# A change to a kernel

A Trainium2 kernel in raw Bass. Each change is traced through the code before it is run; then its result is given, and at the end why.

## The inputs

From the reference program:

~~~python
D_MODEL = 2048
BATCH = 1
SEQ = 256
DEPTH = 2
N_META = 16
CONF_W = 1024
CONF_K = 31
SC_W = 1024
SC_K = 3
AB_SIZES = (CONF_W, CONF_W, SC_W, SC_W, SC_W)
AB_IN = sum(AB_SIZES)
GLA_HEADS = 4
GLA_DK = 128
GLA_DV = 256
GLA_QK = GLA_HEADS * GLA_DK
GLA_V = GLA_HEADS * GLA_DV
GLA_RANK = 16
GLA_GATE_NORM = 16.0
GLA_CHUNK = 64
GLA_SIZES = (GLA_QK, GLA_QK, GLA_V, GLA_V, GLA_RANK)
RW_HEADS = 16
RW_N = 64
RW_W = RW_HEADS * RW_N
RW_DECAY_RANK = 64
RW_A_RANK = 64
RW_G_RANK = 128
RW_SIZES = (RW_W, RW_W, RW_W, RW_DECAY_RANK, RW_A_RANK, RW_G_RANK)
GLA_COLS = sum(GLA_SIZES)
RW_COLS = sum(RW_SIZES)
CD_IN = GLA_COLS + RW_COLS
RW_GN_EPS = 64e-5
D_FF = 5632
FFN_K = 3
EPS = 1e-6
LN_EPS = 1e-5
N_EVEN = (DEPTH + 1) // 2
N_ODD = DEPTH // 2
_first_inputs = first_inputs
_narrow_inputs = first_inputs
DEPTH_2 = 1
BRANCH_WIDTH = 1024
N_BRANCH = 3
A_HEADS = 8
A_KEY = 128
A_VAL = BRANCH_WIDTH // A_HEADS
A_FDIM = A_HEADS * A_KEY
A_CHUNK = 64
B_HEADS = 8
B_CONV = 4
def setup_inputs(seed=0):
    out = dict(first_inputs(seed))
    for name, value in second_inputs(seed + 1).items():
        if name != "x":
            out[name + "_2"] = value
    return out
def setup_inputs(seed=0):
    import zlib
    import numpy as np
    out = dict(_drawn_inputs(seed))
    spreads = {}
    factors = {'ssd_d_2': 64.0}
    for name, (base, spread) in spreads.items():
        noise = np.random.default_rng([zlib.crc32(name.encode()), seed]).standard_normal(out[name].shape)
        drawn = base * np.exp(spread * noise) if base else spread * noise
        out[name] = jnp.asarray(drawn.astype(out[name].dtype))
    for name, factor in factors.items():
        out[name] = (out[name] * factor).astype(out[name].dtype)
    return out
~~~

## The kernel

This version passes the check below. Parts that the changes do not touch are left out, as marked.

~~~python
import numpy as np
import concourse.bass as bass
from concourse import mybir
F32 = mybir.dt.float32
F32R = mybir.dt.float32r
I32 = mybir.dt.int32
ALU = mybir.AluOpType
ACT = mybir.ActivationFunctionType
P = 128
D = 2048
DK = D // P
META, SEQ = 16, 256
T = META + SEQ
TILES = [(0, META), (META, P), (META + P, P)]
CW = 1024 // P
CONF_K, SC_K, FFN_K, CONV_K = 31, 3, 3, 4
D_FF = 5632
FF = D_FF // P
FH = FF // 2
# ... lines 20 to 32 left out
XBC = [8, 10, 0, 1, 2, 3, 9, 11, 4, 5, 6, 7]
# ... lines 34 to 41 left out
TWO = dict(dt=0, xbc=1, cz=13, f=21, q=29, i=37, bx=45, az=53, bz=61, mix=69)
# ... lines 43 to 69 left out
def plan(a):
    def tiles(ap, first, per, kt=DK):
        view = ap.rearrange("(k p) n -> p k n", p=P)[:, 0:kt, :]
        return [(kt, P, lambda i, u=u: columns(view, first, i, per, u)) for u in range(per)]
    ab, cd, w2 = a["ab_w_in"][0], a["cd_w_in"][0], a["w_in_2"][0]
    ph = {}
# ... lines 76 to 79 left out
    for half in (1, 0):
        jobs += [(CW, P, lambda i, half=half, u=u: abo[:, CW * half:CW * (half + 1), P * u:P * (u + 1)]) for u in range(DK)]
    ph["ab"] = Phase(1, jobs)
    def ffn(layer):
        for f in range(2):
            up = a["ffn_w_up"][layer]
            val, gate = tiles(up, f * FH * P, 2), tiles(up, D_FF + f * FH * P, 2)
# ... lines 87 to 99 left out
        return (DK, P, lambda i, c=c: cdv[:, :, c:c + P])
# ... lines 101 to 106 left out
    for half in range(2):
# ... lines 108 to 113 left out
        return (DK, P, lambda i, c=c: w2v[:, :, c:c + P])
# ... lines 115 to 119 left out
        jobs.append((CW, P, lambda i, u=u, n=n: wo[:, n * CW:(n + 1) * CW, u * P:(u + 1) * P]))
    ph["two"] = Phase(1, jobs)
# ... lines 122 to 130 left out
def build(nc, a, out):
    ph = plan(a)
    at = [(nc.sbuf_base + 63) // 64 * 64]
    def place(name, shape, dt=F32, offset=None):
        size = 4
        for s in shape[1:]:
            size *= s
        if offset is None:
            offset = at[0]
            at[0] += (size + 63) // 64 * 64
        return nc.alloc_sbuf_tensor_at(name, shape, dt, offset=offset), offset
    raw, _ = place("raw", [P, RING, PART, P])
    w_hi, _ = place("w_hi", [P, SLOTS, PART, P], F32R)
    w_lo, _ = place("w_lo", [P, SLOTS, PART, P], F32R)
    h, _ = place("h", [P, DK, T])
    x_off = (at[0] + 1023) // 1024 * 1024 + 320
    at[0] = x_off + 8 * DK * X_W + 64
    x_hi, _ = place("x_hi", [P, DK, X_W], F32R, x_off)
    x_lo, _ = place("x_lo", [P, DK, X_W], F32R, x_off + 4 * DK * X_W)
    work2, _ = place("work2", [P, 2 * DK * X_W], F32, x_off)
    xm_hi, _ = place("xm_hi", [P, DK, T], F32R, x_off)
    xm_lo, _ = place("xm_lo", [P, DK, T], F32R, x_off + 4 * DK * T)
    x2_hi, _ = place("x2_hi", [P, DK, SEQ], F32R, x_off)
    x2_lo, _ = place("x2_lo", [P, DK, SEQ], F32R, x_off + 4 * DK * SEQ)
    spare, _ = place("spare", [P, 2048], F32, x_off + 8 * DK * SEQ)
    lam_at, _ = place("lam_at", [P, 40])
    vec, _ = place("vec", [P, NROWS])
    ident, _ = place("ident", [P, P])
    ones, _ = place("ones", [P, P])
    pair_ones, _ = place("pair_ones", [P, P])
# ... lines 161 to 167 stand in the diff
    eps, _ = place("eps", [P, 5])
    omka, _ = place("omka", [P, CW])
    ommu, _ = place("ommu", [P, 26])
    half_w0, _ = place("half_w0", [P, CW])
    half_a0, _ = place("half_a0", [P, CW])
    dskip, _ = place("dskip", [P, CW])
    small, _ = place("small", [16, 4])
    side, _ = place("side", [P, 2048])
    eps_ones, _ = place("eps_ones", [P, P])
    at[0] = (at[0] + 703) // 1024 * 1024 + 320
    arena, arena_off = place("arena", [P, 20480])
# ... lines 179 to 185 stand in the diff
        for s in shape:
            n *= s
        v = buf[:, first:first + n]
        if len(shape) == 1:
            return v
        names = "abcd"[:len(shape)]
        return v.rearrange(f"p ({' '.join(names)}) -> p {' '.join(names)}", **dict(zip(names, shape)))
    def col(name, tile=0):
        first = VOFF[name]
        if isinstance(tile, int):
            return vec[:, first + tile:first + tile + 1]
        return vec[:, first:][:, bass.ds(tile, 1)]
    def cols(name, n, tile=0):
        return vec[:, VOFF[name] + tile:VOFF[name] + tile + n]
    sem = nc.alloc_semaphore
    loaded = [sem(f"loaded{r}") for r in range(RING)]
    rounded = sem("rounded")
    split = sem("split")
    multiplied = sem("multiplied")
    drained = [sem(f"drained{b}") for b in range(2)]
    met = sem("met")
    params_in, masks_made = sem("params_in"), sem("masks_made")
# ... lines 208 to 215 stand in the diff
    side_in = sem("side_in")
    seg_made = sem("seg_made")
    padded = sem("padded")
    out_turned, out_kept, out_stored = sem("out_turned"), [sem(f"out_kept{b}") for b in range(2)], sem("out_stored")
    zeroed = sem("zeroed")
    def trio(name):
        return sem(f"{name}_vector"), sem(f"{name}_scalar"), sem(f"{name}_tensor")
    def meet(eng, name):
        eng.drain().then_inc(met, 1)
        eng.wait_ge(met, 4 * MEETINGS[name])
    def part_early(pe):
        pe.drain().then_inc(met, 1)
    passed = sem("passed")
    def settle(eng):
        eng.sem_inc(passed, 1)
# ... lines 231 to 251 left out
    def split_part(dve, p, i, v, kt):
        j = p.base + v
        dve.wait_ge(rounded, i * len(p.parts) + (j + 1))
        nc.vector.tensor_tensor(w_lo[:, j % SLOTS, 0:kt], raw[:, j % RING, 0:kt],
                                w_hi[:, j % SLOTS, 0:kt].bitcast(F32), ALU.subtract).then_inc(split, 1)
    def run_phase(eng, p, work, prepare, last=False):
# ... lines 258 to 271 left out
    def result_ready(eng, p, i, u):
        eng.wait_ge(multiplied, i * len(p.parts) + (p.base + p.last[u] + 1 + SLOTS))
# ... lines 274 to 289 left out
    def bank(name, u):
        return (results[name][0] + u) % 2
    def bank_free(pe, name, i, u):
        first, per = results[name]
        pe.wait_ge(drained[bank(name, u)], i * (per // 2) + ((first + u) // 2 + 1))
    def result_out(eng, name, i, u):
        first, per = results[name]
        eng.wait_ge(drained[bank(name, u)], i * (per // 2) + ((first + u) // 2 + 2))
    def phases_out(eng, name):
        first = results[name][0]
        for b in range(2):
            eng.wait_ge(drained[b], (first - b + 1) // 2 + 1)
# ... lines 302 to 359 left out
    def tile_of(buf, first, i, per):
        if isinstance(i, int):
            return buf[:, first + per * i]
        return buf[:, first:][:, bass.ds(i * per, 1)].rearrange("p a t -> p (a t)")
    xn = view(arena, 0, DK, T)
    SQ_AT = {"ab_out": 13600, "down01": 16256, "cd_out": 6416, "down11": X0_AT + 2 * DK * SEQ, "out": 15400}
# ... lines 366 to 368 left out
    sq_made, sq_used, sq_summed = sem("sq_made"), [sem(f"sq_used{b}") for b in range(2)], sem("sq_summed")
    BEHIND = {"ab_out": 0, "down01": 1, "cd_out": 2, "down11": 3, "out": 4}
    def square_tile(act, name, i, u, per, c0):
        act.wait_ge(sq_used[u % 2], i * (per // 2) + (BEHIND[name] * (DK // 2) + u // 2 + 1))
        nc.scalar.activation(sq_tile[name][:, u % 2, c0:T], tile_of(h, u, i, per)[:, c0:T], ACT.Square).then_inc(sq_made, 1)
# ... lines 374 to 383 left out
    def two_squares(act, i, u):
        act.wait_ge(sq_used[u % 2], i + (BEHIND["down11"] * (DK // 2) + 1))
        x = tile_of(h, u, i, 2)[:, META:T]
# ... lines 387 to 393 stand in the diff
        total, squares = sq_sum["down11"], sq_tile["down11"]
        nc.gpsimd.memset(total, 0.0)
        nc.gpsimd.memset(gain_sum, 0.0)
# ... lines 397 to 403 left out
    def two_roots_tensor(pe):
        pe.wait_ge(sq_summed, BEHIND["down11"] + 1)
        total = sq_sum["down11"][:, META:T]
        nc.tensor.matmul(ps[:, 2, 0:SEQ], ones[:], gain_sum[:, META:T], start=True, stop=False)
        nc.tensor.matmul(ps[:, 2, 0:SEQ], eps_ones[:], total, start=False, stop=True).then_inc(norm_sum, 1)
        nc.tensor.matmul(ps[:, 3, 0:SEQ], ones[:], total, start=True, stop=True).then_inc(norm_sum, 1)
    def two_roots_scalar(act):
        for n in range(2):
            act.wait_ge(norm_sum, 5 + n)
            nc.scalar.activation(roots[:, n], ps[:, 2 + n, 0:SEQ], ACT.Ln, bias=eps[:, (4, 0)[n]:(4, 0)[n] + 1], scale=1.0 / D)
# ... lines 414 to 428 stand in the diff
            pe.wait_ge(sq_summed, BEHIND[behind] + 1)
            nc.tensor.matmul(ps[:, 2, 0:w], ones[:], sq_sum[behind][:, c0:T], start=True, stop=True).then_inc(norm_sum, 1)
            return
# ... lines 432 to 436 left out
    def norm_scalar(act, n, c0, split_out, behind=None, after=None, hi=x_hi):
# ... lines 438 to 444 left out
        nc.scalar.activation(ps[:, 3, 0:w], ps[:, 2, 0:w], ACT.Sqrt, bias=eps[:, 0:1], scale=1.0 / D).then_inc(norm_std, 1)
        for g in range(4) if split_out else ():
            t = slice(4 * g, 4 * g + 4)
            act.wait_ge(norm_xn, 4 * n + g + 1)
            nc.scalar.activation(hi[:, t, 0:w], xn[:, t, 0:w], ACT.Copy).then_inc(norm_hi[n], 1)
    def norm_vector(dve, n, c0, gain, to=None, hi=x_hi, lo=x_lo):
        w = T - c0
        def low(g):
            t = slice(4 * g, 4 * g + 4)
            dve.wait_ge(norm_hi[n], g + 1)
            nc.vector.tensor_tensor(lo[:, t, 0:w], xn[:, t, 0:w], hi[:, t, 0:w].bitcast(F32), ALU.subtract).then_inc(norm_lo[n], 1)
        dve.wait_ge(norm_std, n + 1)
# ... lines 457 to 473 left out
    def ffn_scalar(act, layer, f):
# ... lines 475 to 477 left out
        def high(i, s):
            act.wait_ge(hid_made, i * 2 + (n0 + s + 1))
            nc.scalar.activation(tile_of(hid_hi[layer], s, i, 2)[:, 0:w - c], f_hid[:, s, c:w], ACT.Copy).then_inc(hid_hi_made, 1)
# ... lines 481 to 494 left out
        def squares(i, u):
            if u % 2:
                result_out(act, name2, i, u // 2)
# ... lines 498 to 502 left out
    def ffn_vector(dve, layer, f):
# ... lines 504 to 506 left out
        def low(i, s):
            dve.wait_ge(hid_hi_made, i * 2 + (n0 + s + 1))
            nc.vector.tensor_tensor(tile_of(hid_lo[layer], s, i, 2)[:, 0:w - c], f_hid[:, s, c:w],
                                    tile_of(hid_hi[layer], s, i, 2)[:, 0:w - c].bitcast(F32), ALU.subtract).then_inc(hid_lo_made, 1)
        def work(i, u):
# ... lines 512 to 514 left out
            dst, acc = (f_gate if is_gate else f_val), ps[:, bank(name, u), 0:w]
            dve.wait_ge(hid_tap, i * 4 + (2 * n0 + u + 1))
            for back in (1, 2):
                mm = nc.vector.scalar_tensor_tensor(out=dst[:, s, back:w], in0=acc[:, 0:w - back],
                                                    scalar=ffn_tap(layer, f, 2 - back, is_gate, i, s),
                                                    in1=dst[:, s, back:w], op0=ALU.mult, op1=ALU.add)
                if back == 1:
                    dve.drain()
            mm.then_inc(drained[bank(name, u)], 1)
# ... lines 524 to 528 left out
                dve.drain()
                low(i, 1)
        run_phase(dve, p, work, split_part)
# ... lines 532 to 541 stand in the diff
            if u % 2:
                result_ready(dve, p2, i, u)
                t = tile_of(h, u // 2, i, 2)[:, META * layer:T]
                nc.vector.tensor_tensor(t, ps[:, bank(name2, u // 2), 0:T - META * layer], t, ALU.add).then_inc(drained[bank(name2, u // 2)], 1)
            if u == 3 and layer and f:
                dve.drain()
                low_input(i, 1)
        run_phase(dve, p2, add, split_part)
    def ffn_tensor(pe, layer, f):
        multiply_phase(pe, f"up{layer}{f}", T - TAIL * layer, None if f else norm_lo[2 * layer + 1])
        wide = T - META * layer
        name, half = f"down{layer}{f}", FH // 2
        p = ph[name]
        with pe.Fori(0, p.n) as i:
            for u, (kt, w, _) in enumerate(p.jobs):
# ... lines 557 to 560 left out
                multiply_job(pe, p, i, u, ps[:, bank(name, u // 2), 0:wide],
# ... lines 562 to 569 left out
    s_hi, s_lo = (nc.alloc_sbuf_tensor_at(f"s_{what}", [P, CW, T], F32R, offset=arena_off + 4 * first) for what, first in (("hi", 14416), ("lo", 16592)))
# ... lines 571 to 574 left out
    conv_made, s_made, s_hi_made, s_lo_made, a_lo_made = (sem(name) for name in ("conv_made", "s_made", "s_hi_made", "s_lo_made", "a_lo_made"))
    tap_made, tap_used = sem("tap_made"), sem("tap_used")
# ... lines 577 to 589 left out
    def ab_scalar(act):
        def work(u):
            kind_, t = ab_kind(u)
            acc, free = ps[:, bank("ab", u), 0:T], drained[bank("ab", u)]
# ... lines 594 to 603 left out
        def taps():
            first = 4 * (POOL_TILES[0] + 1) + 0.2
            step = (CONV_END - first) / (CONF_K * len(POOL_TILES))
            for n, tile in enumerate(POOL_TILES):
                for t in range(CONF_K):
                    yield first + (n * CONF_K + t) * step
                    src, wt, j = ab_a[:, tile, t:t + T], col("ab_conf_dw", t * CW + tile), n * (CONF_K - 1) + t - 1
                    if t == 0:
                        result_out(act, "ab", 0, 2 * tile + 1)
                        nc.scalar.activation(ab_conv[:, tile], src, ACT.Identity, scale=wt, bias=col("ab_conf_dw_b", tile)).then_inc(tap_made, 1)
# ... lines 614 to 644 left out
    def ab_vector(dve):
        def work(u):
            kind_, t = ab_kind(u)
            acc, free = ps[:, bank("ab", u), 0:T], drained[bank("ab", u)]
            if kind_ in "vx":
                result_ready(dve, ph["ab"], 0, u)
                result_out(dve, "ab", 0, u - 1)
                dst, by = (ab_a[:, t, CONF_K - 1:], ab_sig[:, t]) if kind_ == "v" else (ab_s[:, t, SC_K - 1:], ab_sc[:, t])
                nc.vector.tensor_tensor(dst, acc, by, ALU.mult).then_inc(free, 1)
# ... lines 654 to 657 left out
        def conv():
            first = 4 * (VECTOR_TILES[-1] + 1) + 0.2
            for t in range(CONF_K):
                yield first + t * (CONV_END - first) / CONF_K
                dve.drain()
                for tile in VECTOR_TILES:
                    wt, dst = col("ab_conf_dw", t * CW + tile), ab_conv[:, tile]
# ... lines 665 to 669 left out
        def shorts():
            for k in range(CW):
                dst = ab_sig[:, k]
# ... lines 673 to 682 left out
                nc.vector.tensor_tensor(ab_sb[:, k], ab_sb[:, k], dst, ALU.mult).then_inc(s_made, 1)
                yield short_at(k, SC_K + 1)
                dve.wait_ge(s_hi_made, k + 1)
                nc.vector.tensor_tensor(s_lo[:, k], ab_sb[:, k], s_hi[:, k].bitcast(F32), ALU.subtract).then_inc(s_lo_made, 1)
        def layer_norm():
# ... lines 688 to 691 left out
            nc.vector.tensor_tensor(ab_conv, ab_conv, mean, ALU.subtract).then_inc(ab_v, 1)
# ... lines 693 to 701 left out
            for half in range(2):
# ... lines 703 to 705 left out
                nc.vector.tensor_tensor(x_lo[:, t, 0:T], ab_conv[:, t], x_hi[:, t, 0:T].bitcast(F32), ALU.subtract).then_inc(a_lo_made, 1)
        weave(upto, conv(), shorts(), layer_norm())
        upto(len(ph["ab"].parts))
    def ab_tensor(pe):
        def operand(u, k):
# ... lines 711 to 717 left out
            if u == 0 and k % 4 == 0:
                pe.wait_ge(norm_lo[0], k // 4 + 1)
# ... lines 720 to 819 left out
    def gla_scalar(act):
# ... lines 821 to 825 left out
        nc.scalar.activation(g_e, g_e, ACT.Exp, scale=-1.0)
# ... lines 827 to 830 left out
        act.wait_ge(gla_v, GLA_V["summed"])
        done(nc.scalar.activation(g_x, g_cum, ACT.Exp, scale=1.0 / GLA_NORM))
        yield 12
        nc.scalar.activation(g_e, g_cum, ACT.Exp, scale=-1.0 / GLA_NORM)
# ... lines 835 to 838 left out
        done(nc.scalar.activation(g_end, g_end, ACT.Exp, scale=1.0 / GLA_NORM))
# ... lines 840 to 857 left out
        done(nc.scalar.activation(g_x, g_x, ACT.Exp, scale=-0.5))
    def gla_tensor(pe):
# ... lines 860 to 866 left out
        for hd, at in enumerate(HEAD_AT):
# ... lines 868 to 880 left out
            pe.wait_ge(gla_s, GLA_S[f"kept{hd}"])
# ... lines 882 to 908 left out
    class Lane:
        def __init__(self, n):
# ... lines 911 to 935 left out
            self.row_sem = sem(f"rw{n}_rows")
    lanes = [Lane(n) for n in range(2)]
    rws_s, RWS_S = sem("rws_scalar"), order("low")
# ... lines 939 to 965 left out
        L, mult, add, sub, n = lanes[lane_n], ALU.mult, ALU.add, ALU.subtract, META
# ... lines 967 to 1041 left out
        L, mult, add, sub, n = lanes[lane_n], ALU.mult, ALU.add, ALU.subtract, P
# ... lines 1043 to 1138 left out
            tensor("gate")
# ... lines 1140 to 1446 left out
    cd_hi, cd_lo, z_tap = sem("cd_hi"), sem("cd_lo"), sem("z_tap")
# ... lines 1448 to 1464 left out
    def cd_vector(dve):
        for g in range(2 + PAIRS_RW):
# ... lines 1467 to 1469 left out
            nc.vector.tensor_tensor(xm_lo[:, x, 0:CD_W], src, xm_hi[:, x, 0:CD_W].bitcast(F32), ALU.subtract).then_inc(cd_lo, 1)
    def what(u):
# ... lines 1472 to 1478 left out
    def mid_scalar(act):
        keep = {"k": 4, "q": 0, "v": 8}
        def work(u):
# ... lines 1482 to 1488 left out
            acc, free = ps[:, bank("mid", u), 0:T], drained[bank("mid", u)]
            if name == "glr":
                nc.scalar.activation(g_low, ps[0:META, bank("mid", u), 0:T], ACT.Copy).then_inc(free, 1)
# ... lines 1492 to 1503 left out
            else:
                nc.scalar.activation(zg[:, keep[name] + t], acc, ACT.Copy).then_inc(free, 1)
# ... lines 1506 to 1514 left out
    def mid_vector(dve):
        def work(u):
            name, t = what(u)
            acc, free = ps[:, bank("mid", u), :], drained[bank("mid", u)]
# ... lines 1519 to 1531 left out
    def mid_tensor(pe):
        def operand(u, k):
# ... lines 1534 to 1539 left out
            if u == 0 and k % 4 == 0:
                pe.wait_ge(norm_lo[2], k // 4 + 1)
# ... lines 1542 to 1545 left out
    S2 = SEQ
    TOKT = S2 // P
    HALF = [slice(0, 4), slice(4, 8)]
    SLOT = 2048
    def slot(n, *shape):
        buf, first = (arena, n * SLOT) if n < 10 else (spare, 0)
        return view(buf, first, *(shape or (CW, S2)))
    def log1p_vector(dve, e, s, s2, acc, step=lambda: None):
# ... lines 1554 to 1570 left out
    def kind(u):
        name = [n for n in TWO if TWO[n] <= u][-1]
        return name, u - TWO[name]
    NX, GROUPS, SH = 12, 2, 16
    PAIRS = CW // GROUPS
    ROUNDS = CW // 2
    c_x, c_z, o_c = view(arena, 4 * SLOT, NX, S2), slot(8), slot(6)
    c_dt, c_e, c_s, c_s2, c_log, c_cum, c_dec = (arena[0:SH, 3 * SLOT + 256 * n:3 * SLOT + 256 * n + 256] for n in range(7))
    c_sel = spare[0:SH, 0:4 * P].rearrange("p (a b) -> p a b", b=P)
    c_l = view(spare, 512, 4, TOKT, P)
    c_cq = view(spare, 1536, 4, P)
    c_btok, c_cb = view(arena, 2 * SLOT, TOKT, P), view(arena, 2 * SLOT + 256, TOKT, P)
# ... lines 1583 to 1589 stand in the diff
    ssd_v, ssd_s, ssd_t = trio("ssd")
    SSD_V = order("summed", "tok", *[f"{st}{n}" for n in range(ROUNDS)
                                     for st in (*(("cb",) if n == 0 else ()), "sel", "turned0_", "turned1_", "xend", "scores0_", "scores1_", "y",
                                                *(("cb",) if n == 1 else ()))], "gated0", "gated1", "o_c")
    SSD_S = order("dt_e", "to_end", *[f"{st}{n}" for n in range(ROUNDS) for st in ("decay0_", "decay1_", "state")], "cz", "squared", "rstd")
# ... lines 1595 to 1599 left out
    h_q, h_b, h_a, h_k, h_v, h_z = slot(0), slot(1), slot(3, NH2 * TOKT, P), slot(4), slot(7), slot(8)
# ... lines 1601 to 1603 left out
    h_vtok, h_ktok = view(arena, 5 * SLOT, HB * TOKT, P), view(arena, 5 * SLOT + 1024, HB, P)
    h_state = view(arena, 5 * SLOT + 1536, HB, P)
# ... lines 1606 to 1615 left out
    HH_S = order("vtok0", "out0", "squared0", "rstd0", "silu", "vtok1", "out1", "squared1", "rstd1")
# ... lines 1617 to 1621 left out
    l_xc, l_r, l_i, l_h, l_z = slot(9), slot(4), slot(1), slot(3), slot(10)
# ... lines 1623 to 1628 left out
    LRU_S = order("lambda", "gates0", "gates1", "a0", "a1", "silu")
    LRU_T = order("gates0", "gates1")
    CAT_HI = {n: nc.alloc_sbuf_tensor_at(f"cat_hi{n}", [P, CW, S2], F32R, offset=arena_off + 4 * SLOT * at_) for n, at_ in ((2, 2), (0, 0), (1, 9))}
    CAT_LO = {n: nc.alloc_sbuf_tensor_at(f"cat_lo{n}", [P, CW, S2], F32R, offset=at_) for n, at_ in
              ((2, arena_off + 4 * SLOT * 6), (0, arena_off + 4 * SLOT * 8), (1, x_off + 8 * DK * SEQ))}
    CAT = {2: slot(6), 0: slot(8), 1: slot(10)}
    gate = view(arena, 7 * SLOT, 4, S2)
    cat_hi_made, cat_lo_made, summed = sem("cat_hi_made"), sem("cat_lo_made"), sem("summed")
    def cat_high(act, n):
        for t in HALF:
            nc.scalar.activation(CAT_HI[n][:, t], CAT[n][:, t], ACT.Copy).then_inc(cat_hi_made, 1)
    def cat_low(dve, n):
# ... lines 1641 to 1680 stand in the diff
                    gate_scalar(act, u, g)
                elif MIX[g][0] == BRANCHES[-1]:
# ... lines 1683 to 1690 stand in the diff
                nc.scalar.activation(c_e, c_dt, ACT.Abs, bias=small[:, 0:1])
                nc.scalar.activation(l_lam[:, 0], cols("rglru_lambda_2", CW), ACT.Abs)
                act.drain()
# ... lines 1694 to 1715 stand in the diff
        act.wait_ge(ssd_v, SSD_V["summed"])
        done(nc.scalar.activation(c_dec, c_dec, ACT.Exp))
        for n, at in enumerate(SSD_AT):
            upto(at + 2)
            for e in range(2):
                h2 = slice(2 * e, 2 * e + 2)
                act.wait_ge(ssd_v, SSD_V[f"turned{e}_{n}"])
                nc.scalar.activation(c_grow[:, h2], ps[:, 2 + e].rearrange("p (a b) -> p a b", b=S2)[:, :, P:], ACT.Exp)
                done(nc.scalar.activation(c_l[:, h2], c_l[:, h2], ACT.Exp))
            upto(at + 6)
# ... lines 1726 to 1731 stand in the diff
            act.wait_ge(ssd_v, SSD_V[f"gated{half}"])
            mm = nc.scalar.activation(c_sq[:, t], c_x[:, t], ACT.Square)
        done(mm)
        upto(SSD_END + 4)
        act.wait_ge(ssd_t, SSD_T["sums"])
        nc.scalar.activation(c_std, ps[:, 2, :].rearrange("p (a b) -> p a b", b=S2), ACT.Ln, bias=eps[:, 0:1], scale=1.0 / 512)
        act.drain()
        done(nc.scalar.activation(c_std, c_std, ACT.Exp, scale=-0.5))
# ... lines 1740 to 1745 stand in the diff
        done(mm)
        for half, t in enumerate(HALF):
            upto(HG_READY[1] + half)
            nc.scalar.activation(h_e[0][:, t], h_b[:, t], ACT.Abs)
        act.drain()
        for half, t in enumerate(HALF):
# ... lines 1752 to 1754 left out
        for half, t in enumerate(HALF):
            upto(HG_READY[3] + half)
            done(nc.scalar.activation(h_e[0][:, t], h_e[0][:, t], ACT.Ln, bias=eps[:, 3:4]))
        for n in range(2, STEPS + 2):
# ... lines 1759 to 1764 left out
            else:
                e, b = h_e[0][:, HALF[n % 2]], h_b[:, HALF[n % 2]]
# ... lines 1767 to 1769 left out
        for g, at in enumerate(HH_AT):
# ... lines 1771 to 1778 left out
            done(nc.scalar.activation(h_o[:, HALF[g]], ps[:, 6:8].rearrange("p a (b c) -> p (a b) c", c=S2), ACT.Copy))
# ... lines 1780 to 1782 left out
            act.wait_ge(hh_t, HH_T[f"sums{g}"])
            r = h_rstd[:, HALF[g]]
            nc.scalar.activation(r, ps[:, 2:4].rearrange("p a (b c) -> p (a b) c", c=S2), ACT.Ln, bias=eps[:, 0:1], scale=1.0 / P)
# ... lines 1786 to 1791 stand in the diff
        cat_high(act, 0)
        done = lambda ins: ins.then_inc(lru_s, 1)
        for half, t in enumerate(HALF):
            upto(LRU_AT + 1 + 3 * half)
            act.wait_ge(lru_t, LRU_T[f"gates{half}"])
            for first, dst, bias in ((2 + 4 * half, l_r, "rglru_ba_2"), (4 - 2 * half, l_i, "rglru_bx_2")):
                for k in range(4):
                    mm = nc.scalar.activation(dst[:, 4 * half + k], ps[:, first + k // 2, (k % 2) * S2:(k % 2 + 1) * S2], ACT.Sigmoid,
                                              bias=col(bias, 4 * half + k))
                if dst is l_r:
                    upto(LRU_AT + 2 + 3 * half)
            done(mm)
        for half, t in enumerate(HALF):
            upto(LRU_STEP[half])
            act.wait_ge(lru_v, LRU_V[f"log_a{half}"])
            nc.scalar.activation(l_i[:, t], l_r[:, t], ACT.Tanh)
        for half, t in enumerate(HALF):
# ... lines 1809 to 1811 left out
        for half, t in enumerate(HALF):
# ... lines 1813 to 1815 left out
        for half, t in enumerate(HALF):
            upto(LRU_STEP[6 + half])
            nc.scalar.activation(l_u[:, t], l_u[:, t], ACT.Exp, scale=-0.5)
        act.drain()
        for half, t in enumerate(HALF):
            upto(LRU_STEP[8 + half])
# ... lines 1822 to 1827 stand in the diff
        act.wait_ge(lru_v, LRU_V["o_b"])
# ... lines 1829 to 1840 stand in the diff
                nc.vector.tensor_tensor(c_dt, acc[0:SH], roots[0:SH, 0], ALU.mult).then_inc(drained[bank("two", u)], 1)
# ... lines 1842 to 1868 stand in the diff
        dve.wait_ge(seg_made, 3)
        moved = [12]
        def step():
# ... lines 1872 to 1881 left out
        nc.vector.tensor_tensor_scan(c_cum, seg[0:SH, 0:S2], c_s, 0.0, ALU.mult, ALU.add)
        dve.drain()
        cum = c_cum.rearrange("p (a b) -> p a b", b=P)
        done(nc.vector.tensor_tensor(c_dec.rearrange("p (a b) -> p a b", b=P), cum[:, :, P - 1:].to_broadcast([SH, TOKT, P]), cum, ALU.subtract))
# ... lines 1886 to 1896 left out
        def scores(g):
            dve.wait_ge(ssd_t, SSD_T[f"cb{g}"])
            nc.vector.tensor_copy(c_btok, ps[:, 7, 0:S2].rearrange("p (a b) -> p a b", b=P))
            done(nc.vector.tensor_tensor(c_cb, ps[:, 7, S2:2 * S2].rearrange("p (a b) -> p a b", b=P),
# ... lines 1901 to 1943 left out
        dve.wait_ge(ssd_s, SSD_S["cz"])
        dve.drain()
        for half, t in enumerate(HALF):
# ... lines 1947 to 1955 left out
        for half, t in enumerate(HALF):
# ... lines 1957 to 1990 left out
        for half, t in enumerate(HALF):
# ... lines 1992 to 2004 left out
        for g, t in enumerate(HALF):
            upto(HH_AT[g] + 9 + g)
            dve.wait_ge(hh_s, HH_S["silu"])
            nc.vector.tensor_tensor(h_o[:, t], h_o[:, t], h_rstd[:, t], ALU.mult)
            dve.drain()
            for k in range(t.start, t.stop):
                mm = nc.vector.scalar_tensor_tensor(out=h_z[:, k], in0=h_o[:, k], scalar=col("hgrn_norm_w_2", k), in1=h_z[:, k],
# ... lines 2012 to 2016 left out
        for half, t in enumerate(HALF):
            upto(LRU_AT + 2 + 3 * half)
            dve.wait_ge(lru_s, LRU_S[f"gates{half}"])
            nc.vector.tensor_tensor(l_r[:, t], l_r[:, t], l_lam[:, 3, t].unsqueeze(2).to_broadcast([P, 4, S2]), ALU.mult)
            done(nc.vector.tensor_tensor(l_xc[:, t], l_xc[:, t], l_i[:, t], ALU.mult))
        dve.drain()
        for half, t in enumerate(HALF):
            upto(LRU_STEP[8 + half] + 0.7)
            dve.wait_ge(lru_s, LRU_S[f"a{half}"])
            nc.vector.tensor_tensor(l_xc[:, t], l_xc[:, t], l_i[:, t], ALU.mult)
            dve.drain()
            done(nc.vector.tensor_tensor(l_xc[:, t], l_xc[:, t], l_u[:, t], ALU.mult))
            dve.drain()
            upto(LRU_STEP[8 + half] + 1.7)
            for k in range(t.start, t.stop):
                nc.vector.tensor_tensor_scan(l_h[:, k], l_r[:, k], l_xc[:, k], 0.0, ALU.mult, ALU.add)
            dve.drain()
        upto(LRU_STEP[11] + 1)
        dve.wait_ge(lru_s, LRU_S["silu"])
        done(nc.vector.tensor_tensor(l_z, l_h, l_z, ALU.mult))
        upto(LRU_STEP[11] + 3)
        cat_low(dve, 1)
        upto(len(ph["two"].parts))
    def two_tensor(pe):
        def operand(u, k):
            name, t = kind(u)
            if name == "mix" and t % 2:
                n = MIX[t // 2][0]
                if k == 0 and t < 6 * MIXED:
# ... lines 2046 to 2056 stand in the diff
        upto(2)
        two_roots_tensor(pe)
        upto(17)
# ... lines 2060 to 2065 left out
        def scores(g):
            pe.wait_ge(x_silu, 2 if g == 0 else 8)
            for j in range(TOKT):
                cols_ = slice(j * P, (j + 1) * P)
                nc.tensor.transpose(ps[:, 7, cols_], c_x[:, 8 + g, cols_], ident[:])
                mm = nc.tensor.matmul(ps[:, 7, S2 + j * P:S2 + (j + 1) * P], c_x[:, 8 + g, cols_], c_x[:, 10 + g, cols_], start=True, stop=True)
            done(mm)
        scores(0)
        for n, at in enumerate(SSD_AT):
# ... lines 2075 to 2078 left out
            for e in range(2):
                for hh in range(2):
                    nc.tensor.matmul(ps[:, 2 + e, hh * S2:(hh + 1) * S2], c_sel[:, 2 * e + hh], c_cum, start=True, stop=True)
                for j in range(TOKT):
                    mm = nc.tensor.transpose(ps[:, 4, e * S2 + j * P:e * S2 + (j + 1) * P], c_x[:, tile + e, j * P:(j + 1) * P], ident[:])
# ... lines 2084 to 2158 left out
        for half, t in enumerate(HALF):
# ... lines 2160 to 2173 left out
    d_turned, start_v, a_exp = sem("d_turned"), sem("start_vector"), sem("a_exp")
    input_in = [sem(f"input_in{half}") for half in range(2)]
# ... lines 2176 to 2182 left out
        for half in range(2):
# ... lines 2184 to 2186 left out
    def load_params(sp):
        def load(dst, src):
            sp.dma_start(dst, src).then_inc(params_in, 16)
# ... lines 2190 to 2200 left out
    x_squared, vec_made = sem("x_squared"), sem("vec_made")
# ... lines 2202 to 2227 left out
    def start_vector(dve):
# ... lines 2229 to 2233 left out
        dve.wait_ge(norm_std, 1)
# ... lines 2235 to 2241 left out
        def low(g):
            t = slice(4 * g, 4 * g + 4)
            dve.wait_ge(norm_hi[0], g + 1)
            nc.vector.tensor_tensor(x_lo[:, t, 0:T], xn[:, t], x_hi[:, t, 0:T].bitcast(F32), ALU.subtract).then_inc(norm_lo[0], 1)
# ... lines 2246 to 2263 left out
        for half, name in ((half_w0, "cd_rw_w0"), (half_a0, "cd_rw_a0")):
# ... lines 2265 to 2268 left out
    def start_scalar(act):
# ... lines 2270 to 2276 left out
        nc.scalar.activation(ps[:, 3, 0:T], ps[:, 3, 0:T], ACT.Sqrt, bias=eps[:, 0:1], scale=1.0 / D).then_inc(norm_std, 1)
        for g in range(4):
            t = slice(4 * g, 4 * g + 4)
            act.wait_ge(norm_xn, g + 1)
            nc.scalar.activation(x_hi[:, t, 0:T], xn[:, t], ACT.Copy).then_inc(norm_hi[0], 1)
# ... lines 2282 to 2293 left out
    def end_keep(eng, parity):
        for b in range(parity, 8, 2):
            eng.wait_ge(out_turned, b + 1)
            dst = stage_out[:, b // 4, (b % 4) * 512:(b % 4 + 1) * 512]
            if parity:
                nc.scalar.activation(dst, ps[:, (b + 4) % 8, :], ACT.Copy).then_inc(out_kept[1], 1)
            else:
                nc.vector.tensor_copy(dst, ps[:, (b + 4) % 8, :]).then_inc(out_kept[0], 1)
# ... lines 2302 to 2307 left out
    def triangle(pool, buf, block, sign, strict):
        n = P // block
        v = buf.rearrange("p (a b) -> p a b", b=block) if n > 1 else buf
        def keep(of_block, of_column, base, mult):
# ... lines 2312 to 2325 left out
    def start_pool(pool):
        pool.sem_inc(split, RING)
        pool.sem_inc(multiplied, SLOTS)
        for b in range(2):
            pool.sem_inc(drained[b], 1)
# ... lines 2331 to 2341 left out
        nc.gpsimd.memset(up16[:], -1.0)
# ... lines 2343 to 2349 left out
        triangle(pool, up16[:], 16, 1, 1)
# ... lines 2351 to 2361 left out
    def mid_pool(pool):
# ... lines 2363 to 2367 left out
        pool.wait_ge(gla_v, GLA_V["summed"])
        scan_starts(pool, [(0, 1, 1), (META, RW_CHUNK, SEQ // RW_CHUNK)])
        pool.wait_ge(lanes[0].bv, PAIRS_RW // 2 * len(BODY_V))
        sum_squares(pool, "cd_out", TAIL)
    def level_pool(pool):
# ... lines 2373 to 2376 left out
        for level, m in enumerate(LEVELS, 1):
            triangle(pool, level_mask[:, level], 2 * m, 0, 0)
            v = level_mask[:, level].rearrange("p (a b) -> p a b", b=2 * m)
            pool.drain()
            nc.gpsimd.affine_select(out=v, in_=v, pattern=[[2 * m, P // (2 * m)], [0, 2 * m]], compare_op=ALU.is_ge, fill=0.0,
                                    base=m - 1, channel_multiplier=-1)
# ... lines 2383 to 2389 stand in the diff
        pool.wait_ge(hg_v, HG_V["ready1"])
        pool.dma_start(wx, a["rglru_wx_2"][0].rearrange("h i j -> i h j")).then_inc(side_in, 16)
        pool.wait_ge(hh_t, HH_T["turned1"])
        sum_squares(pool, "out", META)
    block = nc.Block()
    with block:
# ... lines 2396 to 2401 left out
        def _(act):
# ... lines 2403 to 2410 left out
            norm_scalar(act, 2, 0, True, "down01", hi=xm_hi)
# ... lines 2412 to 2421 left out
        def _(dve):
# ... lines 2423 to 2427 left out
            norm_vector(dve, 1, 0, lambda k: col("norm_ffn", k))
# ... lines 2429 to 2484 left out
~~~

## The check

Each version is built for the chip and then run in the instruction-level simulator with its race detector on. The run must end, and the outputs must be finite and agree with the reference within bounds. A version can fail by a data race, a semaphore race, a deadlock, NaN or inf, wrong values, a read of memory that it has not written, or a refusal by the build. The simulator fills memory that was never written with NaN and refuses most reads of bytes that still belong to an earlier tile.

## Change 1, to the kernel above

~~~diff
--- before.py
+++ after.py
@@ -161,7 +161,7 @@
     le, _ = place("le", [P, P])
     le64, _ = place("le64", [P, P])
     rw_mask, _ = place("rw_mask", [P, 4, P])
-    up16, _ = place("up16", [P, P])
+    up16, up16_off = place("up16", [P, P])
     low16, _ = place("low16", [P, P])
     low21, _ = place("low21", [P, P])
     seg, _ = place("seg", [P, T])
@@ -179,7 +179,6 @@
     hid_hi = [place(f"hid_hi{n}", [P, FH, w], F32R, arena_off)[0] for n, w in enumerate(HID_W)]
     hid_lo = [place(f"hid_lo{n}", [P, FH, w], F32R, arena_off + 4 * FH * w)[0] for n, w in enumerate(HID_W)]
     X0_AT = 2 * FH * SEQ
-    x0_hi, x0_lo = (place(f"x0_{what}", [P, DK, SEQ], F32R, arena_off + 4 * (X0_AT + DK * SEQ * n))[0] for n, what in enumerate(("hi", "lo")))
     ps = nc.alloc_psum_tensor("ps", [P, 8, 512], F32)
     def view(buf, first, *shape):
         n = 1
@@ -208,8 +207,8 @@
     rows_turned = sem("rows_turned")
     x_turned, x_kept = sem("x_turned"), sem("x_kept")
     norm_sq, norm_hi, norm_lo = ({n: sem(f"norm_{what}{n}") for n in which}
-                                 for what, which in (("sq", (4, 5)), ("hi", (0, 1, 2, 3, 5)), ("lo", (0, 1, 2, 3, 5))))
-    x0_hi_made, x0_lo_made, x2_xn = sem("x0_hi_made"), sem("x0_lo_made"), sem("x2_xn")
+                                 for what, which in (("sq", (4, 5)), ("hi", (0, 1, 2, 3)), ("lo", (0, 1, 2, 3))))
+    x2_hi_made, x2_lo_made = sem("x2_hi_made"), sem("x2_lo_made")
     norm_sum, norm_std, norm_xn = sem("norm_sum"), sem("norm_std"), sem("norm_xn")
     hid_tap, hid_silu, hid_made = sem("hid_tap"), sem("hid_silu"), sem("hid_made")
     hid_hi_made, hid_lo_made = sem("hid_hi_made"), sem("hid_lo_made")
@@ -387,7 +386,7 @@
         nc.scalar.activation(sq_tile["down11"][:, u % 2, META:T], x, ACT.Square)
         nc.scalar.activation(x, x, ACT.Copy, scale=col("norm_final", i * 2 + u))
         act.drain()
-        nc.scalar.activation(tile_of(x0_hi, u, i, 2), x, ACT.Copy, scale=col("norm_w_2", i * 2 + u)).then_inc(x0_hi_made, 1)
+        nc.scalar.activation(tile_of(x2_hi, u, i, 2), x, ACT.Copy, scale=col("norm_w_2", i * 2 + u)).then_inc(x2_hi_made, 1)
         nc.scalar.activation(gain_tile[:, u % 2, META:T], x, ACT.Square).then_inc(sq_made, 1)
     def sum_two(pool):
         pool.wait_ge(norm_sum, 4)
@@ -414,15 +413,9 @@
         act.drain()
         for n in range(2):
             nc.scalar.activation(roots[:, n], roots[:, n], ACT.Exp, scale=-0.5).then_inc(norm_std, 1)
-    def two_norm_pool(pool):
-        pool.wait_ge(norm_std, 5)
-        for k in range(DK):
-            mm = nc.gpsimd.tensor_tensor(x2_in[:, k], h[:, k, META:T], roots[:, 0], ALU.mult)
-            if k % 4 == 3:
-                mm.then_inc(x2_xn, 1)
     roots = rw_mask[:].rearrange("p (a b) c -> p a (b c)", b=2)
-    x2_in = view(arena, 0, DK, SEQ)
-    SWITCH = 6
+    x_raw, _ = place("x_raw", [P, SEQ], F32, up16_off)
+    gated = sem("gated")
     def norm_tensor(pe, n, c0, behind=None):
         w = T - c0
         if behind is not None:
@@ -532,10 +525,10 @@
         name2 = f"down{layer}{f}"
         p2 = ph[name2]
         def low_input(i, s):
-            dve.wait_ge(x0_hi_made, i * 2 + (s + 1))
-            nc.vector.scalar_tensor_tensor(out=tile_of(x0_lo, s, i, 2), in0=tile_of(h, s, i, 2)[:, META:T],
-                                           scalar=col("norm_w_2", i * 2 + s), in1=tile_of(x0_hi, s, i, 2).bitcast(F32),
-                                           op0=ALU.mult, op1=ALU.subtract).then_inc(x0_lo_made, 1)
+            dve.wait_ge(x2_hi_made, i * 2 + (s + 1))
+            nc.vector.scalar_tensor_tensor(out=tile_of(x2_lo, s, i, 2), in0=tile_of(h, s, i, 2)[:, META:T],
+                                           scalar=col("norm_w_2", i * 2 + s), in1=tile_of(x2_hi, s, i, 2).bitcast(F32),
+                                           op0=ALU.mult, op1=ALU.subtract).then_inc(x2_lo_made, 1)
         def add(i, u):
             if u == 2 and layer and f:
                 low_input(i, 0)
@@ -1583,7 +1576,6 @@
     c_xtok, c_xend = view(arena, 2 * SLOT + 512, 2, TOKT, P), view(arena, 2 * SLOT + 1024, 2, P)
     c_state, c_grow = view(arena, 2 * SLOT + 1280, 2, P), view(arena, 2 * SLOT + 1536, 4, P)
     c_tok = view(arena, 3 * SLOT + 1792, 3, TOKT, SH)
-    x_raw = view(arena, 2 * SLOT + 1536, 2, S2)
     x_tapped = sem("x_tapped")
     c_sq, c_std = slot(9), view(spare, 0, GROUPS, S2)
     x_tap, x_silu, dt_kept = sem("x_tap"), sem("x_silu"), sem("dt_kept")
@@ -1641,40 +1633,33 @@
         for half, t in enumerate(HALF):
             dve.wait_ge(cat_hi_made, 2 * BRANCHES.index(n) + half + 1)
             nc.vector.tensor_tensor(CAT_LO[n][:, t], CAT[n][:, t], CAT_HI[n][:, t].bitcast(F32), ALU.subtract).then_inc(cat_lo_made, 1)
+    def kept(eng, name):
+        result_out(eng, "two", 0, TWO[name] + CW - 2)
+        result_out(eng, "two", 0, TWO[name] + CW - 1)
+    def gate_vector(dve, u, g):
+        result_ready(dve, ph["two"], 0, u)
+        nc.vector.tensor_tensor(gate[:, g % 4], ps[:, bank("two", u), 0:S2], roots[:, 0], ALU.mult).then_inc(drained[bank("two", u)], 1)
     def gate_scalar(act, u, g):
-        result_ready(act, ph["two"], 0, u)
-        if g >= 4:
-            act.wait_ge(summed, g - 3)
-        nc.scalar.activation(gate[:, g % 4], ps[:, bank("two", u), 0:S2], ACT.Tanh, scale=0.5).then_inc(drained[bank("two", u)], 1)
+        result_out(act, "two", 0, u)
+        nc.scalar.activation(gate[:, g % 4], gate[:, g % 4], ACT.Tanh, scale=0.5).then_inc(gated, 1)
     def branch_vector(dve, u, g):
         x = h[:, MIX[g][1], META:]
         if MIX[g][0] == BRANCHES[0]:
             if g == 0:
-                dve.wait_ge(x2_xn, 4)
                 dve.wait_ge(norm_std, 6)
             nc.vector.tensor_tensor(x, x, roots[:, 1], ALU.mult)
         result_ready(dve, ph["two"], 0, u)
-        result_out(dve, "two", 0, u - 1)
+        dve.wait_ge(gated, g + 1)
         nc.vector.scalar_tensor_tensor(out=gate[:, g % 4], in0=gate[:, g % 4], scalar=1.0, in1=ps[:, bank("two", u), 0:S2],
                                        op0=ALU.add, op1=ALU.mult).then_inc(drained[bank("two", u)], 1)
         dve.drain()
         nc.vector.scalar_tensor_tensor(out=x, in0=gate[:, g % 4], scalar=0.5, in1=x, op0=ALU.mult, op1=ALU.add).then_inc(summed, 1)
     def two_scalar(act):
-        keep = {"cz": c_z, "f": h_b, "q": h_q, "i": h_v, "az": h_z, "bz": l_z}
-        def high_input(g):
-            act.wait_ge(x2_xn, g + 1)
-            for k in range(4 * g, 4 * g + 4):
-                mm = nc.scalar.activation(x2_hi[:, k], x2_in[:, k], ACT.Copy, scale=col("norm_w_2", k))
-            mm.then_inc(norm_hi[5], 1)
         def silu(n):
-            if TWO["xbc"] + n < SWITCH:
-                act.wait_ge(x_tapped, n + 1)
-            else:
-                result_out(act, "two", 0, TWO["xbc"] + n)
+            act.wait_ge(x_tapped, n + 1)
             nc.scalar.activation(c_x[:, XBC[n]], c_x[:, XBC[n]], ACT.Silu, bias=col("ssd_conv_b_2", XBC[n])).then_inc(x_silu, 1)
         def work(u):
             name, t = kind(u)
-            acc = ps[:, bank("two", u), 0:S2]
             if name == "mix":
                 g = t // 2
                 if t % 2 == 0:
@@ -1683,8 +1668,6 @@
                     act.wait_ge(summed, g + 1)
                     square_tile(act, "out", 0, MIX[g][1], 2, META)
                 return
-            if 2 <= u < SWITCH:
-                high_input(u - 2)
             if name == "dt":
                 two_roots_scalar(act)
                 result_out(act, "two", 0, u)
@@ -1694,22 +1677,17 @@
                 nc.scalar.activation(c_e, c_e, ACT.Exp, scale=-1.0).then_inc(ssd_s, 1)
                 nc.scalar.activation(l_lam[:, 0], l_lam[:, 0], ACT.Exp, scale=-1.0).then_inc(lru_s, 1)
                 return
-            if u < SWITCH:
+            if name == "xbc":
                 result_out(act, "two", 0, u)
-                acc = x_raw[:, u % 2]
-            else:
-                result_ready(act, ph["two"], 0, u)
-            if name == "xbc":
-                nc.scalar.activation(c_x[:, XBC[t]], acc, ACT.Copy, scale=col("ssd_conv_w_2", 3 * NX + XBC[t])).then_inc(x_tap, 1)
+                nc.scalar.activation(c_x[:, XBC[t]], x_raw[:], ACT.Copy, scale=col("ssd_conv_w_2", 3 * NX + XBC[t])).then_inc(x_tap, 1)
                 if t:
                     silu(t - 1)
             elif name == "bx":
-                nc.scalar.activation(l_xc[:, t], acc, ACT.Identity, scale=col("rglru_conv_w_2", 3 * CW + t),
+                result_out(act, "two", 0, u)
+                nc.scalar.activation(l_xc[:, t], x_raw[:], ACT.Identity, scale=col("rglru_conv_w_2", 3 * CW + t),
                                      bias=col("rglru_conv_b_2", t)).then_inc(x_tap, 1)
-            else:
-                if name == "cz" and t == 0:
-                    silu(NX - 1)
-                nc.scalar.activation(keep[name][:, t], acc, ACT.Copy).then_inc(drained[bank("two", u)], 1)
+            elif name == "cz" and t == 0:
+                silu(NX - 1)
         upto = stream(act, "two", round_part, work)
         done = lambda ins: ins.then_inc(ssd_s, 1)
         upto(16)
@@ -1726,6 +1704,7 @@
             act.wait_ge(ssd_t, SSD_T[f"state{n}"])
             done(nc.scalar.activation(c_state, ps[:, 5, 0:S2].rearrange("p (a b) -> p a b", b=P), ACT.Copy))
         upto(SSD_END - 2)
+        kept(act, "cz")
         done(nc.scalar.activation(c_z, c_z, ACT.Silu))
         upto(SSD_END + 1)
         for half, t in enumerate(HALF):
@@ -1740,6 +1719,7 @@
         done = lambda ins: ins.then_inc(hg_s, 1)
         upto(HG_READY[0])
         act.wait_ge(ssd_v, SSD_V["o_c"])
+        kept(act, "f")
         for half, t in enumerate(HALF):
             upto(HG_READY[0] + half)
             mm = nc.scalar.activation(h_k[:, t], h_b[:, t], ACT.Sigmoid, scale=-1.0)
@@ -1786,6 +1766,7 @@
             act.drain()
             done(nc.scalar.activation(r, r, ACT.Exp, scale=-0.5))
             if g == 0:
+                kept(act, "az")
                 done(nc.scalar.activation(h_z, h_z, ACT.Silu))
         upto(HH_AT[1] + 11)
         act.wait_ge(hh_v, HH_V["o_a1"])
@@ -1822,6 +1803,8 @@
             done(nc.scalar.activation(l_i[:, t], l_i[:, t], ACT.Sqrt, scale=-2.0))
         for half, t in enumerate(HALF):
             upto(LRU_STEP[10 + half])
+            if half == 0:
+                kept(act, "bz")
             mm = nc.scalar.activation(l_z[:, t], l_z[:, t], ACT.Silu)
         done(mm)
         upto(LRU_STEP[11] + 2)
@@ -1829,12 +1812,11 @@
         cat_high(act, 1)
         upto(len(ph["two"].parts))
     def two_vector(dve):
+        keep = {"cz": c_z, "f": h_b, "q": h_q, "i": h_v, "az": h_z, "bz": l_z}
         taps = {"xbc": (c_x, XBC, "ssd_conv_w_2", NX), "bx": (l_xc, range(CW), "rglru_conv_w_2", CW)}
         def work(u):
             name, t = kind(u)
             acc = ps[:, bank("two", u), 0:S2]
-            for g in {3: (0,), 4: (1,), 5: (2, 3)}.get(u, ()):
-                low_input(g)
             if name == "dt":
                 dve.wait_ge(norm_std, 5)
                 result_ready(dve, ph["two"], 0, u)
@@ -1842,27 +1824,24 @@
             if name in taps:
                 buf, tiles, weight, n = taps[name]
                 dst = buf[:, tiles[t]]
-                if u < SWITCH:
-                    result_ready(dve, ph["two"], 0, u)
-                    nc.vector.tensor_tensor(x_raw[:, u % 2], acc, roots[:, 0], ALU.mult).then_inc(drained[bank("two", u)], 1)
-                    acc = x_raw[:, u % 2]
-                    dve.drain()
+                result_ready(dve, ph["two"], 0, u)
+                dve.drain()
+                nc.vector.tensor_tensor(x_raw[:], acc, roots[:, 0], ALU.mult).then_inc(drained[bank("two", u)], 1)
+                dve.drain()
                 dve.wait_ge(x_tap, t + 1 + (NX if name == "bx" else 0))
                 for back in range(1, CONV_K):
-                    mm = nc.vector.scalar_tensor_tensor(out=dst[:, back:], in0=acc[:, 0:S2 - back], scalar=col(weight, (3 - back) * n + tiles[t]),
+                    mm = nc.vector.scalar_tensor_tensor(out=dst[:, back:], in0=x_raw[:, 0:S2 - back], scalar=col(weight, (3 - back) * n + tiles[t]),
                                                         in1=dst[:, back:], op0=ALU.mult, op1=ALU.add)
                     if back < CONV_K - 1:
                         dve.drain()
-                mm.then_inc(x_tapped if u < SWITCH else drained[bank("two", u)], 1)
-            elif name == "mix" and t % 2:
-                branch_vector(dve, u, t // 2)
+                if name == "xbc":
+                    mm.then_inc(x_tapped, 1)
+            elif name in keep:
+                result_ready(dve, ph["two"], 0, u)
+                nc.vector.tensor_tensor(keep[name][:, t], acc, roots[:, 0], ALU.mult).then_inc(drained[bank("two", u)], 1)
+            elif name == "mix":
+                (branch_vector if t % 2 else gate_vector)(dve, u, t // 2)
         upto = stream(dve, "two", split_part, work)
-        def low_input(g):
-            dve.wait_ge(norm_hi[5], g + 1)
-            for k in range(4 * g, 4 * g + 4):
-                mm = nc.vector.scalar_tensor_tensor(out=x2_lo[:, k], in0=x2_in[:, k], scalar=col("norm_w_2", k), in1=x2_hi[:, k].bitcast(F32),
-                                                    op0=ALU.mult, op1=ALU.subtract)
-            mm.then_inc(norm_lo[5], 1)
         done = lambda ins: ins.then_inc(ssd_v, 1)
         upto(6)
         dve.wait_ge(ssd_s, SSD_S["dt_e"])
@@ -2046,11 +2025,7 @@
                     pe.wait_ge(cat_lo_made, 2 * BRANCHES.index(n) + 2)
                 return CAT_HI[n][:, k], CAT_LO[n][:, k]
             if u == 0:
-                pe.wait_ge(x0_lo_made, k + 1)
-            if u < SWITCH:
-                return x0_hi[:, k], x0_lo[:, k]
-            if u == SWITCH and k % 4 == 0:
-                pe.wait_ge(norm_lo[5], k // 4 + 1)
+                pe.wait_ge(x2_lo_made, k + 1)
             return x2_hi[:, k, 0:S2], x2_lo[:, k, 0:S2]
         upto = stream_tensor(pe, "two", operand)
         done = lambda ins: ins.then_inc(ssd_t, 1)
@@ -2383,7 +2358,7 @@
             pool.drain()
             nc.gpsimd.memset(v[:, :, 0:m], 0.0)
     def two_pool(pool):
-        two_norm_pool(pool)
+        pool.wait_ge(norm_std, 5)
         pool.dma_start(wa, a["rglru_wa_2"][0].rearrange("h i j -> i h j")).then_inc(side_in, 16)
         pool.wait_ge(ssd_v, SSD_V["o_c"])
         nc.gpsimd.memset(h_a, 0.0).then_inc(zeroed, 1)
~~~

### Trace

1. Hunks in order.
- `up16_off` is captured; `x0_hi`/`x0_lo` leave the arena.
- Semaphores 5 of `norm_hi`/`norm_lo`, `x0_*_made` and `x2_xn` go; `x2_hi_made` and `x2_lo_made` come.
- `two_squares` and `low_input` write `x2_hi`/`x2_lo` during down11.
- `two_norm_pool`, `x2_in` and `SWITCH` go; `x_raw` becomes [P,256] at `up16_off`; `gated` is new.
- Gates: DVE scales PSUM into `gate`, ACT does tanh in place. `kept` is new.
- ACT no longer reads result banks in "two"; DVE evacuates all units, multiplying by `roots[:, 0]`.
- `kept` waits precede the reads of `c_z`, `h_b`, `h_z` and `l_z`.
- `two_vector` gets `keep`, a single `x_raw`, `x_tapped` for xbc only, and an early `drained` for bx.
- `two_tensor` waits `x2_lo_made` at u=0; of `two_norm_pool`, `two_pool` keeps only `pool.wait_ge(norm_std, 5)`.

2. Arithmetic. Every non-CAT operand is now h·w without the row factor. Per token the factor is constant over the contraction, so `acc * roots[:, 0]` restores it. dt already did this. xbc and bx go through `x_raw`, the six kept names through `keep`, and even mix units through `gate_vector`. Odd mix units use `CAT_HI`/`CAT_LO` and take no factor, as required. Biases are added after scaling. Tanh has scale 0.5 on the scaled value, as before.

3. Early write of x2. `x2_hi` spans `x_off` to +16384 bytes and `x2_lo` to +32768, where `x_hi`/`x_lo` fed up11. Could PE still be reading them? In `squares`, ACT first does `result_out(act, name2, i, u // 2)`. That needs the DVE add of a down11 result, which waits `multiplied`. The Trainium skill's TensorE page has matmuls starting and completing in program order, so up11 is complete. `x2_lo` is written only after `dve.wait_ge(x2_hi_made, i * 2 + (s + 1))`. `spare` begins at +32768, so it is not covered. The place of `gain_tile` is left out.

4. Counts of `x2_lo_made`. `low_input(i, 0)` and `low_input(i, 1)` give 2 per trip and 16 in all. PE at u=0 waits 1, 8 for k=7, and 16 for k=15. The old u=6 wait on `norm_lo[5]` has no remaining producer or consumer in the printed code.

5. `x_raw` bytes. `up16` and `low16` are 512 bytes each, with 64-byte rounding, so the 1024 bytes cover exactly these two and stop at `low21`. Could another tensor have been overlaid on them by offset? The old line was `up16, _`, so that offset was never kept. Whether any part of "two" reads either mask is in left-out lines; the printed uses are setup. The first write follows a "two" result, after every earlier phase's PE work.

6. `x_raw` with one buffer. xbc t=0: DVE writes it and increments `drained`; ACT passes `result_out`, copies to `c_x` and raises `x_tap` to 1; DVE waits 1 and taps. At t=1 DVE has passed `x_tap` 1, so ACT's read is over, and `dve.drain()` covers the DVE's own last tap read. t=6 needs `x_tap` 7 and t=11 needs 12. bx needs 13 to 20 and ACT supplies them. Does `silu(t-1)` block this? It stands after the `x_tap` increment of t and waits `x_tapped` t, given by DVE before its unit t. No cycle. At cz t=0, `silu(NX - 1)` waits 12, which is the final count.

7. `drained`. dt, xbc, bx, keep, even mix and odd mix each increment exactly once, all on DVE. `result_out` for u asks one more than `bank_free` for u, matching the starting increment in `start_pool`. Banks alternate, so no unit's count is skipped. ACT leaving the result banks also removes one possible PSUM conflict.

8. bx loses its increment after the taps. Who then orders the readers of `l_xc`? The DVE's own later reads follow `dve.wait_ge(lru_s, ...)` and drains. PE's gate matmuls stand in left-out lines. ACT's LRU section comes after `cat_high(act, 0)`, after all of the HGRN output, and DVE's HGRN output code has drains after the bx units. An increment seen by PE from later DVE work therefore covers the taps, provided the PE block is placed accordingly. This is the widest remaining exposure.

9. Kept buffers, ACT readers. `kept(act, "cz")` waits units 19 and 20; f gives 27 and 28, az 59 and 60, bz 67 and 68. DVE increments in order, so all eight tiles are covered. Could `kept` wait for a unit whose weights ACT has not yet rounded? Formerly ACT itself filled `c_z`, `h_z` and the whole of `h_b` before these reads. For f the second half stood just one part later, at `HG_READY[0] + half`, so only an unlikely one-part edge differs; the constant is left out. For bz the wait is at `LRU_STEP[10]`, close to the end of the LRU.

10. Kept buffers, PE and DVE readers. PE passes `bank_free` for unit u+2 only after unit u's DVE store itself has incremented `drained`, so `h_v` is ordered for a transpose well after unit 46. DVE readers of `h_q` now read their own writes, with `dve.drain()` between. Overwrites: `h_z` replaces `c_z`, last multiplied on DVE; `l_z` lands in `spare`, whose SSD users precede `o_c`. HGRN scratch places are left out.

11. Gate. g=0: `gate_vector` fills slot 0, ACT does `result_out`, tanh, `gated` 1; `branch_vector` waits 1. At g=4 slot 0 is rewritten by DVE. The old `summed` wait is gone, but the last reader was DVE in g=0 and the `dve.drain()` in groups 1 to 3 stands between. ACT's tanh of g=0 was closed by `gated`. The final group works the same way. Slot 7 held `h_v`, whose PE reads precede the mix matmul that DVE awaits.

12. Removed waits. `x2_xn` protected Pool's reads of `h` and its writes of `x2_in`; both are gone. Pool's DMA into `wa` still follows `norm_std` 5, which follows both norm sums' `norm_sum` waits on ACT for entry 0 and all squares. `roots[:, 0]` is read by DVE after `dve.wait_ge(norm_std, 5)` in dt. `roots[:, 1]` keeps its wait for 6. PSUM operands: each DVE instruction has one PSUM input, and Pool has none.

13. Weighing. No printed line yields a fault. The riskiest new access is the single `x_raw`, closed by `dve.wait_ge(x_tap, ...)` and the added `dve.drain()`; the bx taps without their own increment and unseen mask or scratch uses leave residual risk of a data race. The forecast is a pass.

Verdict before the run: it passes the check (chance of passing: 77 in 100).

### Result

The version passed the check. It also gave the right result on a Trainium2 chip.

## Why change 1 passed

A near version failed with a data race:

~~~text
RaceCondition: Single-core race (core 0)
WRITE(x_raw_87) without proper synchronization with prior op READ(x_raw_87) which is DVE instruction #2551, but this WRITE is only synchronized with DVE instructions through #2550.
[cut]
~~~

From that version to this one:

~~~diff
--- before.py
+++ after.py
@@ -1826,4 +1826,5 @@
                 dst = buf[:, tiles[t]]
                 result_ready(dve, ph["two"], 0, u)
+                dve.drain()
                 nc.vector.tensor_tensor(x_raw[:], acc, roots[:, 0], ALU.mult).then_inc(drained[bank("two", u)], 1)
                 dve.drain()
~~~

The easiest place to break is the single `x_raw[:]`. Each xbc and bx unit overwrites it, and the previous unit's last tap (`back` 3) reads `x_raw[:, 0:S2 - back]` with no drain after it. `result_ready` waits for matmuls only. `x_tap` orders ACT's read and comes after the write. The added `dve.drain()` before the `tensor_tensor` into `x_raw[:]` waits for that tap.

The near version lacks only this line. Its message names a WRITE of `x_raw_87` against a READ by DVE #2551, synchronized only through #2550. That READ is likely the last tap, since the drains between taps cover the earlier ones. The message does not say whether the unit is xbc or bx.

The passing kernel before the change wrote `x_raw[:, u % 2]`, so the next unit's write took the other slot, and its following `dve.drain()` covered the old tap before the slot came round again. From `SWITCH` on, the taps read PSUM directly.

The deciding rule is the checker's, from the message: a DVE write after a DVE read of the same bytes needs explicit ordering. The skill measures stale same-engine read-after-write, not this write-after-read, so harm from the near version on a chip is not run. This version gave the right result on the chip.

The trace in hindsight. The forecast was right. Step 6 decided it: `x_tap` orders ACT's read of `x_raw`, and `dve.drain()` "covers the DVE's own last tap read", which is exactly the near version's missing line. Recounting gives `x_tap` 1 to 12 for xbc and 13 to 20 for bx, `kept` units 19/20, 27/28, 59/60 and 67/68, and 1024 bytes over two 512-byte masks. One phrase of step 1 is false: DVE evacuates all units, but the odd mix units are not multiplied by `roots[:, 0]`, as step 2 says and `branch_vector` shows. The pass settles, for the simulated run, the doubts of step 5 (mask uses), step 8 (bx taps without their own increment, where the PE block is left out), step 9 (the one-part edge at f) and step 10 (scratch places). Those rested on left-out lines.

To carry over. When a two-slot scratch buffer becomes one slot reused by every unit, check that the last same-engine read of the previous unit is covered by a wait or an explicit drain before the next write, separately from any semaphore that orders only the other engine's read.
